# A change to a kernel

A Trainium2 kernel in raw Bass. Each change is traced through the code before it is run; then its result is given, and at the end why.

## The inputs

From the reference program:

~~~python
D_MODEL = 1024
BATCH = 1
SEQ = 1024
DEPTH = 2
GRID_W = 64
CTX_LEN = 256
N_EVEN = (DEPTH + 1) // 2
N_ODD = DEPTH // 2
D_FF = -(-(8 * D_MODEL) // (3 * 256)) * 256
NORM_EPS = 1e-6
D_HY = D_MODEL // 2
HY_ORDER = 2
HY_SHORT = 3
HY_EMB = 33
HY_BANDS = (HY_EMB - 1) // 2
HY_FILTER_ORDER = 64
HY_FAST_DECAY = 0.3
HY_SLOW_DECAY = 1.5
HY_TARGET = 1e-2
MLA_HEADS = 8
MLA_NOPE = 64
MLA_ROPE = 32
MLA_V = 64
MLA_Q_RANK = 384
MLA_KV_RANK = 256
MLA_SCALE = (MLA_NOPE + MLA_ROPE) ** -0.5
ROPE_AXIS = MLA_ROPE // 2
ROPE_BASE = 10000.0
Q_BLOCK = 128
EVEN_IN = (HY_ORDER + 1) * D_HY + MLA_Q_RANK + MLA_KV_RANK + MLA_ROPE
EVEN_MIX = D_HY + MLA_HEADS * MLA_V
D_RNN = 1280
RG_BLOCKS = 10
RG_BW = D_RNN // RG_BLOCKS
RG_CONV = 4
RG_C = 8.0
kernel_name = 'hybrid_hyena_mla_rglru_flow_block'
~~~

The reference program's inputs, by name, type and shape:

~~~text
x: float32 [1, 1024, 1024]
c: float32 [1, 1024]
ctx: float32 [1, 256, 1024]
c_ctx: float32 [1024]
ada_w: float32 [2, 1024, 6144]
ada_b: float32 [2, 6144]
norm1_g: float32 [2, 1024]
norm2_g: float32 [2, 1024]
ffn_w_in: float32 [2, 1024, 5632]
ffn_w_out: float32 [2, 2816, 1024]
ev_w_in: float32 [1, 1024, 2208]
hy_short_w: float32 [1, 3, 1536]
hy_short_b: float32 [1, 1536]
hy_w1: float32 [1, 33, 64]
hy_b1: float32 [1, 64]
hy_w2: float32 [1, 64, 64]
hy_b2: float32 [1, 64]
hy_w3: float32 [1, 64, 1024]
hy_freq: float32 [1, 64]
hy_bias: float32 [1, 2, 512]
mla_q_norm_g: float32 [1, 384]
mla_w_uq: float32 [1, 384, 768]
mla_kv_norm_g: float32 [1, 256]
mla_w_ukv: float32 [1, 256, 1024]
mla_qk_g_q: float32 [1, 96]
mla_qk_g_k: float32 [1, 96]
ev_w_out: float32 [1, 1024, 1024]
rg_w_in: float32 [1, 1024, 2560]
rg_conv_w: float32 [1, 4, 1280]
rg_conv_b: float32 [1, 1280]
rg_w_a: float32 [1, 2, 10, 128, 128]
rg_b_a: float32 [1, 2, 1280]
rg_w_x: float32 [1, 2, 10, 128, 128]
rg_b_x: float32 [1, 2, 1280]
rg_lambda: float32 [1, 2, 1280]
rg_w_out: float32 [1, 1280, 1024]
~~~

## The kernel

This version passes the check below. Parts that the changes do not touch are left out, as marked.

~~~python
import math
from contextlib import ExitStack, contextmanager
import numpy as np
import concourse.bass as bass
from concourse import mybir
F32 = mybir.dt.float32
F32R = mybir.dt.float32r
ACT = mybir.ActivationFunctionType
ALU = mybir.AluOpType
AX_X = mybir.AxisListType.X
P = 128
D = 1024
KT = D // P
LAT, CTX = 1024, 256
T = LAT + CTX
NT = T // P
EPS = 1e-6
# ... lines 18 to 21 left out
D_HY = 512
CT = D_HY // P
Q_RANK, KV_RANK, ROPE = 384, 256, 32
NOPE, VD, HEADS = 64, 64, 8
QD = NOPE + ROPE
LT = (Q_RANK + KV_RANK) // P
# ... lines 28 to 51 left out
SS0 = 2000
WS = KT * P
W0 = SS0 + T
S0 = W0 + 2 * WS
X0 = S0 + 4 * WS
H0 = X0 + KT * T
# ... lines 58 to 87 left out
        self.eng, self.sem, self.n, self.extra = eng, sem, 0, 0
# ... lines 89 to 97 left out
        before = self.n
# ... lines 99 to 111 left out
class Kernel:
    def __init__(self, nc, ctx, dram):
        self.nc, self.ctx, self.d, self.placed, self.past = nc, ctx, dram, {}, []
        self.bank = ctx.enter_context(nc.psum_tensor("bank", [P, 8, BANK], F32))
        self.acc = [self.bank[:, 3 * s:3 * s + 3, :].rearrange("p b n -> p (b n)") for s in range(2)]
        self.w = [self.at(f"w_raw{s}", W0 + s * WS, [P, WS]) for s in range(2)]
        self.w_hi = [self.at(f"w_hi{s}", S0 + 2 * s * WS, [P, WS], F32R) for s in range(2)]
        self.w_lo = [self.at(f"w_lo{s}", S0 + (2 * s + 1) * WS, [P, WS], F32R) for s in range(2)]
        self.x = self.at("x", X0, [P, KT, T])
        self.h_pair = self.at("h_pair", H0, [P, 2, KT, T], F32R)
        self.h_hi, self.h_lo = self.h_pair[:, 0], self.h_pair[:, 1]
        self.ss = self.at("ss", SS0, [P, T])
        self.c = c = {name: self.at("c_" + name, at, [P, n]) for name, (at, n) in CONSTS.items()}
        self.ident, self.ones, self.mods, self.coef = c["ident"], c["ones"], c["mods"], c["coef"]
# ... lines 126 to 135 left out
        self.acc_free = [self.sem(f"sums_read{s}") for s in range(2)]
        self.stat_full, self.ms_ready, self.sd_ready = self.sem("stat_full"), self.sem("ms_ready"), self.sem("sd_ready")
        self.rstd_ready, self.bc_full, self.rr_ready = self.sem("rstd_ready"), self.sem("bc_full"), self.sem("rr_ready")
        self.xr_ready, self.h_ready = self.sem("xr_ready"), self.sem("h_ready")
        self.x_stored = self.sem("x_stored")
        self.x_new, self.sq_ready, self.ss_done = self.sem("x_new"), self.sem("sq_ready"), self.sem("ss_done")
# ... lines 142 to 147 stand in the diff
        assert X0 + 9664 + NT * ROPE <= H0
        self.hy_z = self.at("h_z", R0, [P, CT, T])
        self.hy_gate = self.at("h_gate", H0, [P, CT, T])
        self.hy_spec = self.at("h_spec", H0 + 5120, [P, 14, D_HY])
        self.hy_tf = self.at("h_tf", H0 + 12288, [P, TAB])
        self.hy_landed, self.hy_spec_in, self.hy_gate_in = self.sem("y_landed"), self.sem("y_spec_in"), self.sem("y_gate_in")
        home = {"hi": (8, 9, 0, 1, 4, 5, 6, 7), "lo": (2, 3, 10, 11, 12, 13, 14, 15)}
        self.ev_hi, self.ev_lo = ([self.at(f"ev_{part}{kk}", H0 + n * T, [P, T], F32R) for kk, n in enumerate(home[part])]
                                  for part in ("hi", "lo"))
        self.ev_z_hi, self.ev_z_lo, self.ev_z_ctx = self.sem("ev_z_hi"), self.sem("ev_z_ready"), self.sem("ev_z_ctx")
        self.zt_full, self.zt_read = self.sem("y_ztf"), self.sem("y_ztr")
        CH = D_HY // 2
        self.hy_in, self.hy_gates = (self.hy_gate, self.hy_z), (self.hy_z, self.hy_gate)
        self.hy_zt = [[self.at(f"h_zt{o}{h}", at, [P, M_LAT, CH]) for h, at in enumerate(places)]
                      for o, places in enumerate(((R0, H0 + 17792), (X0 + 7168, H0 + 18304)))]
        self.hy_xh = [[self.at(f"h_xh{o}{h}", at, [P, 12, CH]) for h, at in enumerate(places)]
                      for o, places in enumerate(((SS0, H0 + 14720), (X0, X0 + 14 * CH)))]
        self.hy_bt = [[self.at(f"h_bt{o}{h}", at, [P, 10, CH]) for h, at in enumerate(places)]
                      for o, places in enumerate(((R0 + 2048, R0 + 2048), (S0, H0 + 14720)))]
# ... lines 167 to 172 stand in the diff
            self.placed[key] = self.nc.alloc_sbuf_tensor_at(name, shape, dt, offset=BASE + 4 * word)
        return self.placed[key]
    def sem(self, name):
        return self.ctx.enter_context(self.nc.semaphore(name))
    def stage_sem(self, name):
        made = self.nc.alloc_semaphore(name=name)
        self.past.append(made)
        return made
# ... lines 181 to 197 left out
def full(use):
    return use + 2
def split_hi(k, e, s, pair, sem, count):
    e.wait_ge(k.w_full[s], pair * 16 + 16)
    e.wait_ge(sem, count)
    e.activation(k.w_hi[s][:, :], k.w[s][:, :], ACT.Copy).then_inc(k.split_hi[s], 1)
# ... lines 204 to 207 left out
def product(k, e, s, out, kt, rhs, tokens, at=0, stride=P, first=True, last=True, ready=None, base=0):
    for kk in range(kt):
        if ready:
            e.wait_ge(ready, base + kk + 1)
        hi, lo = rhs(kk)
# ... lines 213 to 220 left out
def first_pair(k, e, pair, use, rhs, tokens, base):
# ... lines 222 to 224 left out
    for kk, s in FIRST_ORDER:
        if s == 0:
            e.wait_ge(k.hi_ready, base + kk + 1)
        hi, lo = rhs(kk)
# ... lines 229 to 244 left out
def spare(k, e, count, bank=0):
# ... lines 246 to 250 left out
class Norm:
    def __init__(self, k, n, ss=None, rr_at=R0 + T):
        self.ss = ss or k.ss
# ... lines 254 to 284 left out
    def invert(self, k, e):
        t = self.tiles
        e.wait_ge(k.stat_full, self.n + 1)
        e.tensor_scalar(k.stat[:, 0:t], k.bank[:, 6, 0:t], 1.0 / D, EPS, ALU.mult, ALU.add).then_inc(k.ms_ready, 1)
        e.wait_ge(k.sd_ready, self.n + 1)
        e.reciprocal(k.rstd[:, 0:t], k.stat[:, 0:t]).then_inc(k.rstd_ready, 1)
    def apply(self, k, e):
        def low(kk):
            e.wait_ge(k.hi_ready, self.h_base + kk + 1)
            for who, a, b in self.people:
                ins = e.scalar_tensor_tensor(
                    out=k.h_lo[:, kk, a:b], in0=self.xr[:, kk % 2, a:b], scalar=k.coef_b(self.n, who, kk),
                    in1=k.h_hi[:, kk, a:b].bitcast(F32), op0=ALU.add, op1=ALU.subtract)
            ins.then_inc(k.h_ready, 1)
        for kk in range(KT):
# ... lines 300 to 316 left out
    def invert_root(self, k, e):
        t, n = self.tiles, self.n
        e.wait_ge(k.ms_ready, n + 1)
        e.activation(k.stat[:, 0:t], k.stat[:, 0:t], ACT.Sqrt).then_inc(k.sd_ready, 1)
    def copy_spread(self, k, e):
        for c, (c0, m) in enumerate(self.chunks):
            e.wait_ge(k.bc_full, self.bcs + c + 1)
            e.activation(self.rr[:, c0:c0 + m], k.bank[:, 7 - c % 2, 0:m], ACT.Copy).then_inc(k.rr_ready, 1)
    def modulate(self, k, e):
        n = self.n
        for kk in range(KT):
# ... lines 328 to 331 left out
ADA_FIRST = 2 * KT
ADA_EARLY = 48 - ADA_FIRST
EARLY_BUFS = 4
EARLY_COLUMN_STEPS = 6
class Stream:
    def __init__(self, k):
# ... lines 338 to 340 left out
        self.sums, self.read, self.columns = (k.sem(f"ada_{n}") for n in ("sums", "read", "columns"))
# ... lines 342 to 352 left out
    def products(self, k, e, n):
# ... lines 354 to 356 left out
        if n >= 2:
            e.wait_ge(self.read, n - 1)
        for half in range(2):
# ... lines 360 to 363 left out
        mm.then_inc(self.sums, 1)
    def turn(self, k, e, n):
        e.wait_ge(self.read, n + 1)
        e.matmul(self.turned(k, n), self.row[n % 2][:, :], k.c["pick"][:, :], start=True, stop=True).then_inc(self.columns, 1)
    def copy(self, k, e, n):
        e.wait_ge(self.sums, n + 1)
        if n >= 2:
            e.wait_ge(self.columns, n - 1)
        e.activation(self.row[n % 2][:, :], self.sums_of(k, n), ACT.Copy).then_inc(self.read, 1)
    def scales(self, k, e, steps, n):
        mods = k.mods[:, :].rearrange("p (m w) -> p m w", w=2)
        gain = k.gains[:, n * KT:(n + 1) * KT]
        for who in range(2):
            shift = mods[:, 24 * n:24 * n + 8, who]
            scale = mods[:, 24 * n + 8:24 * n + 16, who]
# ... lines 379 to 381 left out
    def first_columns(self, k, e, steps):
        part = k.mods[:, :].rearrange("p (m w) -> p m w", w=2)[:, 0:ADA_FIRST, :]
        bias = k.ada_b[:, 0:ADA_FIRST].unsqueeze(2).to_broadcast([P, ADA_FIRST, 2])
        steps(e.tensor_tensor(part, part, bias, ALU.add))
        self.scales(k, e, steps, 0)
    def early_columns(self, k, e, steps):
# ... lines 388 to 390 left out
        bias = k.ada_b[:, ADA_FIRST:48].unsqueeze(2).to_broadcast([P, ADA_EARLY, 2])
# ... lines 392 to 394 left out
        steps = Steps(e, self.column_steps)
        steps.n = EARLY_COLUMN_STEPS
# ... lines 397 to 402 left out
        for n, who, at in ((2, 0, 0), (2, 1, 0), (3, 0, 24)):
# ... lines 404 to 407 left out
def butterfly_lat(e, steps, x, y, t):
    def add(o, a, b, lag=0):
# ... lines 410 to 413 left out
        steps(e.scalar_tensor_tensor(out=o, in0=a, scalar=c, in1=b, op0=ALU.mult, op1=op), lag)
    def scale(o, a, c, lag=0):
# ... lines 416 to 446 left out
    steps(e.scalar_tensor_tensor(out=y[:, 1], in0=x[:, 1], scalar=-0.5, in1=x[:, 0], op0=ALU.mult, op1=ALU.add))
# ... lines 448 to 471 left out
def prologue(k):
# ... lines 473 to 479 left out
    sq = k.at("sq_first", R0, [P, KT, T])
    ss = k.at("ss_first", R0 + KT * T, [P, T])
# ... lines 482 to 498 left out
    with nc.Block() as block:
        @block.sync
        def _(e):
# ... lines 502 to 509 left out
            e.dma_start(k.c["pick"][:, :], d["pick"]).then_inc(vectors_landed, 16)
            e.dma_start(k.ones[:, :], d["ones"]).then_inc(ones_landed, 16)
            e.dma_start(k.ident[:, :], d["ident"]).then_inc(ones_landed, 16)
# ... lines 513 to 520 left out
        def _(e):
            for s in range(2):
                e.sem_inc(k.acc_free[s], 1)
                e.sem_inc(k.acc_full[s], 1)
# ... lines 525 to 551 left out
        def _(e):
            setup = Steps(e, decay_steps)
            steps = Steps(e, steps_sem)
            def reduce_angle(n):
                sums = k.acc[0]
# ... lines 557 to 580 left out
            e.tensor_tensor(ss[:, :], sq[:, 0, :], sq[:, 4, :], ALU.add).then_inc(ss_ready, 1)
# ... lines 582 to 588 left out
        def _(e):
# ... lines 590 to 595 left out
            e.activation(sp[:, 20:40], sp[:, 0:20], ACT.Exp, scale=-1.0).then_inc(acts, 1)
            def square(kk):
                e.wait_ge(x_landed, 16)
                e.activation(sq[:, kk, :], k.x[:, kk, :], ACT.Square).then_inc(x_sq, 1)
# ... lines 600 to 620 left out
            e.activation(k.mods[:, 0:2 * ADA_FIRST], k.bank[:, 3, 0:2 * ADA_FIRST], ACT.Copy).then_inc(mods_read, 1)
        @block.gpsimd
        def _(e):
            e.memset(k.silu_c[:, :], 0.0).then_inc(padded, 1)
            for kk in range(1, KT // 2):
# ... lines 626 to 628 left out
                e.tensor_tensor(sq[:, 0, :], sq[:, 0, :], sq[:, kk, :], ALU.add).then_inc(part_done, 1)
            e.sem_inc(k.sq_ready, KT)
            e.sem_inc(k.ss_done, KT)
# ... lines 632 to 639 left out
        for kk in ((4, 5, 6, 7) if i == 2 else (1, 3, 5, 7)):
# ... lines 641 to 644 left out
        at = [(b, kk) for kk in range(4, KT)] + [(b + 1, kk) for kk in (3, 4)]
        for m in range(tiles):
            events[at[m]].append(("tile", p, m))
        at = [(b + 2, kk) for kk in range(2, KT)] + [(b + 3, kk) for kk in (1, 2, 3)]
# ... lines 649 to 652 left out
def even_in(k):
    nc, d, ph = k.nc, k.d, PH["ev_in"]
    norm, ada = k.norm0, k.ada
    lat = k.at("lat", R0, [P, LT, T])
    rope = k.at("rope", R0 + 6400, [P, T])
    uc = k.at("uc", R0 + 7680, [P, 2, T])
    CH = D_HY // 2
# ... lines 660 to 675 left out
    ITEMS, CONV = 2 * ph.pairs, 12
# ... lines 677 to 693 left out
    with nc.Block() as block:
# ... lines 695 to 708 left out
        def _(e):
            def filter_inputs(p):
                order, half = FILTER_PASSES[p]
                cols = slice(order * D_HY + half * CH, order * D_HY + (half + 1) * CH)
                e.dma_start(win[:, :, :], d["window"][:, :, half * CH:(half + 1) * CH]).then_inc(pass_landed, 16)
                for c in range(2):
                    e.dma_start(w3[64 * c:64 * c + HID_F, :], d["hy_w3"][:, cols]).then_inc(pass_landed, 16)
                e.dma_start(bias_row[0:1, :], d["hy_bias"][:, cols]).then_inc(pass_landed, 16)
            e.sem_inc(uc_free, 2)
# ... lines 718 to 720 left out
            for i in range(CONV):
# ... lines 722 to 724 left out
                e.sem_inc(uc_free, 1)
# ... lines 726 to 731 left out
        def _(e):
            def tile(i):
# ... lines 734 to 736 left out
                for kk in range(KT):
                    hi, lo = k.rhs_h(kk)
# ... lines 739 to 769 left out
            def spectrum(p, g):
# ... lines 771 to 777 left out
                x, spread = (xh, SPREAD_LAT[r]) if part == "lat" else (xh_ctx, SPREAD_CTX[r])
# ... lines 779 to 781 left out
            for i in range(2, ITEMS):
                tile(i)
        @block.scalar
        def _(e):
            def copy_spectrum(p, g):
                order, half = FILTER_PASSES[p]
                chans = slice(half * CH, (half + 1) * CH)
# ... lines 789 to 792 left out
                out = (spec if part == "lat" else spec_ctx)[:, 2 * pos:2 * pos + 2, :]
                e.activation(out, k.bank[:, 7, :].rearrange("p (n c) -> p n c", n=2), ACT.Copy).then_inc(spec_read, 1)
                if g == NP - 1:
                    e.wait_ge(spec_read, NP * (p + 1))
                    e.dma_start(d["spec_lat"][order][:, :, chans], spec[:, :, :]).then_inc(spec_stored, 16)
                    e.dma_start(d["spec_ctx"][order][:, :, chans], spec_ctx[:, :, :]).then_inc(spec_stored, 16)
            norm.modulate(k, e)
            for i in range(ITEMS):
# ... lines 801 to 806 stand in the diff
                    e.activation(uc[:, s, :], k.acc[s][:, 0:T], ACT.Identity, scale=taps[:, i, 1:2],
                                 bias=k.hy_b[:, i:i + 1]).then_inc(centre, 1)
                elif i < CONV + LT:
                    if i == CONV:
                        e.wait_ge(hw_ready, NM * len(FILTER_PASSES))
                    if i == CONV + 2:
                        e.wait_ge(xh_ready, 2 * len(FILTER_PASSES))
                        e.wait_ge(spec_stored, 32 * len(FILTER_PASSES))
                    e.activation(lat[:, i - CONV, :], k.acc[s][:, 0:T], ACT.Copy).then_inc(k.acc_free[s], 1)
                else:
                    e.activation(rope[0:ROPE, :], k.acc[s][0:ROPE, 0:T], ACT.Copy).then_inc(k.acc_free[s], 1)
                for kk in range(KT if 1 <= i < ITEMS - 1 else 0):
                    for kind, *which in EVENTS[i + 1, kk]:
                        if kind == "spread":
                            q, = which
                            e.wait_ge(c_spread, q + 1)
                            e.activation(c_row[:, q, :], k.bank[:, 6, :], ACT.Copy).then_inc(c_copied, 1)
# ... lines 824 to 826 left out
        def _(e):
            steps = Steps(e, steps_sem)
            def weigh(p, m):
                first, count = TILES[m]
                tiles = slice(first, first + count)
# ... lines 832 to 834 left out
            def butterflies(p):
# ... lines 836 to 844 left out
                e.sem_inc(xh_ready, 1)
                butterfly_lat(e, steps, hw[:, 0:M_LAT], xh, spec[:, 0:10])
                e.sem_inc(xh_ready, 1)
            def row_sums(n):
# ... lines 849 to 857 left out
                e.sem_inc(early_used, 1)
            norm.apply(k, e)
            for i in range(ITEMS):
# ... lines 861 to 863 left out
                if i < CONV:
                    e.wait_ge(centre, i + 1)
                    n = 0
                    for a, b in ((0, LAT), (LAT, T)):
                        for tap, lo, hi, sh in ((0, a + 1, b, -1), (2, a, b - 1, 1)):
                            ins = e.scalar_tensor_tensor(
                                out=uc[:, s, lo:hi], in0=k.acc[s][:, lo + sh:hi + sh],
                                scalar=taps[:, i, tap:tap + 1], in1=uc[:, s, lo:hi], op0=ALU.mult, op1=ALU.add)
# ... lines 872 to 877 left out
                    e.sem_inc(done, 1)
                for kk in range(KT if 1 <= i < ITEMS - 1 else 0):
                    for kind, *which in EVENTS[i + 1, kk]:
                        if kind == "rows":
                            row_sums(*which)
                        if kind == "tile":
                            p, m = which
                            weigh(p, m)
                            if m == NM - 1:
                                butterflies(p)
# ... lines 888 to 893 stand in the diff
        e.dma_start(t[:, :, :], d[name]).then_inc(k.m_landed, 16)
    e.dma_start(k.gq[:, :], d["gq"]).then_inc(k.m_landed, 16)
    e.dma_start(k.gk[:, :], d["gk"]).then_inc(k.m_landed, 16)
    e.dma_start(k.cos[:, :, :], d["cos"]).then_inc(k.m_landed, 16)
def fold_gains(k, e):
    e.wait_ge(k.m_landed, 80)
    for kk in range(3):
# ... lines 901 to 906 stand in the diff
    rope = k.at("rope", R0 + 6400, [P, T])
# ... lines 908 to 938 stand in the diff
    two = lambda a: a.rearrange("p (b h) c -> p b h c", b=2)
    turned = lambda s, half: k.bank[0:QD, 4 * s + 2 * half:4 * s + 2 * half + 2, :].rearrange("p b (h c) -> p b h c", c=P)
    tokens = lambda a, t: a[0:QD, :, t * P:(t + 1) * P].rearrange("p (b h) c -> p b h c", b=2)
    with nc.Block() as block:
        @block.sync
        def _(e):
            e.dma_start(sin[:, :, :], d["sin"]).then_inc(sin_landed, 16)
            e.dma_start(gain[0:QD, :], d["head_gain"]).then_inc(sin_landed, 16)
# ... lines 947 to 952 stand in the diff
                e.tensor_tensor(sqc[:, s, 0:4:3, :], sqc[:, s, 0:4:3, :], sqc[:, s, 1:5:3, :], ALU.add).then_inc(sq_added, 1)
                e.wait_ge(sq_added, 2 * t + 1)
                e.tensor_tensor(sqc[:, s, 0, :], sqc[:, s, 0, :], sqc[:, s, 2, :], ALU.add).then_inc(sq_added, 1)
        @block.tensor
        def _(e):
            def products(t):
# ... lines 959 to 975 stand in the diff
                mm.then_inc(sums, 1)
# ... lines 977 to 983 stand in the diff
                for h in range(HEADS):
# ... lines 985 to 991 stand in the diff
                turn(t - 1)
            turn(NT - 1)
        @block.scalar
        def _(e):
            def square(t):
                if t >= 2:
                    e.wait_ge(sums, t - 1)
                e.activation(sqc[:, t % 2, :, :], lat[:, :, t * P:(t + 1) * P], ACT.Square).then_inc(sq_ready, 1)
            def queries_out(t):
                e.wait_ge(trq_full, t + 1)
                e.activation(tokens(qT, t), turned(t % 2, 0), ACT.Copy, scale=gain[0:QD, 0:1]).then_inc(q_out, 1)
# ... lines 1003 to 1034 stand in the diff
            for a in range(2):
                for g in range(2):
                    c = 16 * g + 8 * a
# ... lines 1038 to 1084 stand in the diff
    qT = k.at("qT", H0 + 10240, [P, HEADS, T])
    v = k.at("v", X0, [P, NT, HEADS * VD])
    k_hi, k_lo, q_hi, q_lo = ([k.at(f"a_{name}{n}", at + m * T, [P, T], F32R) for n, at in enumerate((R0, X0 + 5120))]
                              for m, name in enumerate(("khi", "klo", "qhi", "qlo")))
    acc = k.at("a_psum", R0 + 5120, [P, 2, 2, BANK])
    ctx_raw = k.at("a_ctx_raw", R0 + 7168, [P, CTX])
    ctx_ri = k.at("a_ctx_ri", R0 + 7424, [P, CTX])
    mx = k.at("a_mx", R0 + 7680, [P, 2, 16], F32R)
    ident_r = k.at("a_ident", R0 + 7712, [P, P], F32R)
    assert R0 + 7840 <= ATT0
    DEPTH = 7
    pT = k.at("probsT", S0, [P, DEPTH, BANK])
    rs = k.at("a_rs", S0 + DEPTH * BANK, [P, BANK])
    attT = k.at("attT", ATT0, [P, 4, T])
    hi_ready, lo_ready, edges = k.stage_sem("a_hi"), k.stage_sem("a_lo"), k.stage_sem("a_edges")
    s_full, mx_done, slot_full, slot_read = k.stage_sem("a_scores"), k.stage_sem("a_max"), k.stage_sem("a_slot"), k.stage_sem("a_slot_read")
    pv_done, ri_ready, att_done, sum_done = (k.stage_sem("a_" + n) for n in ("pv", "ri", "att", "psum"))
    exp_loaded, first_hi = k.stage_sem("a_exp"), k.stage_sem("a_first_hi")
    ci_ready, ctx_done, turn_steps = k.stage_sem("a_ci"), k.stage_sem("a_ctx"), k.stage_sem("a_turn_steps")
# ... lines 1104 to 1116 left out
    def slots(own_row, unit, sums, row, context, turn=None):
# ... lines 1118 to 1142 left out
    with nc.Block() as block:
# ... lines 1144 to 1153 left out
        def _(e):
            def high(h):
                if h >= 2:
                    e.wait_ge(slot_full, unit_slot[(h - 1) * UNITS - 1] + 1)
                e.tensor_copy(k_hi[h % 2][0:QD, :], kT[0:QD, h, :]).then_inc(hi_ready, 1)
                e.tensor_copy(q_hi[h % 2][0:QD, :], qT[0:QD, h, :]).then_inc(hi_ready, 1)
            e.tensor_copy(q_hi[0][0:QD, :], qT[0:QD, 0, :]).then_inc(hi_ready, 2)
            e.tensor_copy(ident_r[:, :], k.ident[:, :]).then_inc(edges, 1)
# ... lines 1162 to 1177 left out
        def _(e):
            def scores(h, j):
# ... lines 1180 to 1182 left out
                if h or j >= 8:
                    e.wait_ge(mx_done, h * NT + j)
# ... lines 1185 to 1195 left out
            def spread(h, p):
                e.wait_ge(mx_done, h * NT + 2 * p + 2 if h or p == 4 else 8)
# ... lines 1198 to 1275 left out
        def _(e):
            def maximum(h, j):
                e.wait_ge(s_full, h * NT + j + 1)
                e.reduce_max(mx[:, h % 2, j:j + 1], score_sums(h, j)[:, 0:T if j < 8 else CTX], AX_X).then_inc(mx_done, 1)
# ... lines 1280 to 1287 left out
            def invert(h, c):
                e.wait_ge(slot_read, sum_slot[h] + 1)
                part = rs[:, c * CTX:(c + 1) * CTX]
                e.reciprocal(part, part).then_inc(ri_ready, 1)
            def scale(h, c):
                e.wait_ge(ri_ready, 2 * h + 2)
                e.wait_ge(pv_done, (h + 1) * NT)
# ... lines 1295 to 1297 left out
            def invert_ctx(h):
                e.wait_ge(slot_read, ctx_slot[h] + 1)
                e.reciprocal(ctx_ri[0:64, :], ctx_raw[64:128, :]).then_inc(ci_ready, 1)
# ... lines 1301 to 1320 left out
            e.tensor_copy(k_hi[0][0:QD, :], kT[0:QD, 0, :]).then_inc(first_hi, 1)
# ... lines 1322 to 1371 left out
        def _(e):
            def row(h, p):
                slot = row_slot[h, p]
                e.wait_ge(slot_full, slot + 1)
                e.activation(q_hi[h % 2][96:97, 256 * p:256 * (p + 1)], k.bank[96:97, slot_bank(slot), 0:256], ACT.Copy,
                             scale=-1.0).then_inc(slot_read, 1)
            def exps(u):
# ... lines 1379 to 1381 left out
                if old >= 0 and old % UNITS < 20:
                    e.wait_ge(pv_done, old // UNITS * NT + old % UNITS // 2 + 1)
# ... lines 1384 to 1388 left out
            def context(h):
# ... lines 1390 to 1393 left out
                e.activation(ctx_raw[:, :], k.bank[:, slot_bank(slot), 0:CTX], ACT.Copy).then_inc(slot_read, 1)
            def row_sums(h):
# ... lines 1396 to 1399 left out
                e.activation(rs[:, :], k.bank[:, slot_bank(slot), :], ACT.Copy).then_inc(slot_read, 1)
            row96 = lambda a: a[96:97, :].rearrange("p (b n) -> p b n", n=P)
            ones = k.ones[96:97, :].unsqueeze(1).to_broadcast([1, NT, P])
            for n in range(2):
                e.activation(row96(k_hi[n]), ones, ACT.Copy).then_inc(edges, 1)
                e.activation(row96(k_lo[n]), ones, ACT.Copy, scale=0.0).then_inc(edges, 1)
                e.activation(row96(q_lo[n]), ones, ACT.Copy, scale=0.0).then_inc(edges, 1)
# ... lines 1407 to 1410 left out
def out_pass(k, e, s, kk, w, x, first=False, last=False, chunks=CHUNKS[T]):
    for c, m in chunks:
        mm = e.matmul(k.acc[s][:, c:c + m], w[s][:, kk * P:(kk + 1) * P], x[kk][:, c:c + m], start=first, stop=last)
    return mm
def out_ahead(k, e, yr_read, sums):
    ph = PH["ev_out"]
    for s in range(2):
        e.wait_ge(k.split_hi[s], ph.w0 + 1)
        e.wait_ge(k.acc_free[s], ph.a0 + 1)
        e.wait_ge(yr_read, 2 * sums)
        for n, kk in enumerate(EV_ORDER[0:6]):
# ... lines 1422 to 1425 left out
        for n, kk in enumerate(EV_ORDER[0:6]):
# ... lines 1427 to 1429 left out
        for kk in EV_ORDER[4:6]:
            for w in (k.w_hi, k.w_lo):
                out_pass(k, e, s, kk, w, k.ev_hi, chunks=[(LAT, CTX)])
def turn_pair(k, e, order, h, m, bank):
    CH = D_HY // 2
# ... lines 1435 to 1469 left out
def hyena(k):
    nc, d = k.nc, k.d
    CH = D_HY // 2
# ... lines 1473 to 1506 left out
    sums = lambda h: k.bank[:, 4 * h:4 * h + 3, :].rearrange("p b n -> p (b n)")
    with nc.Block() as block:
# ... lines 1509 to 1630 left out
        def _(e):
# ... lines 1632 to 1636 left out
            def product_terms(order, part, h, pos):
# ... lines 1638 to 1641 left out
                hr, hi = (table[:, 2 * pos + n, h * CH:(h + 1) * CH] for n in range(2))
# ... lines 1643 to 1713 left out
            for order in range(2):
# ... lines 1715 to 1719 left out
                for pos in range(NL):
                    read = product_terms(order, "lat", 0, pos)
# ... lines 1722 to 1726 left out
                for pos in range(NL):
                    read = product_terms(order, "lat", 1, pos)
                e.wait_ge(sp_read, read)
                e.wait_ge(spec_in, 32 + 32 * order)
                for pos in range(2):
                    for h in range(2):
                        read = product_terms(order, "ctx", h, pos)
# ... lines 1734 to 1782 left out
def even_out(k):
# ... lines 1784 to 1789 left out
    sq = k.at("sq_ev", R0 + CT * T, [P, 2, T])
    source = lambda kk: z[:, kk, :] if kk < CT else attT[:, kk - CT, :]
    rows = gate_rows(k, 0, 2)
    with nc.Block() as block:
# ... lines 1794 to 1804 left out
        def _(e):
            def high(s, kk):
                e.wait_ge(k.ev_z_hi, EV_ORDER.index(kk) + 1)
                out_pass(k, e, s, kk, k.w_hi, k.ev_hi)
                out_pass(k, e, s, kk, k.w_lo, k.ev_hi)
            def low(s, kk):
                n = EV_ORDER.index(kk)
                e.wait_ge(k.ev_z_lo, n + 1)
                mm = out_pass(k, e, s, kk, k.w_hi, k.ev_lo, last=(n == KT - 1))
                if n == KT - 1:
                    mm.then_inc(k.acc_full[s], 1)
# ... lines 1816 to 1877 left out
        self.half = h = self.tokens // 2
        self.banks, self.cols = (1, h) if h <= BANK else (2, h // 2)
# ... lines 1880 to 1891 left out
        at = R0 + room + 3 * WS
# ... lines 1893 to 1915 left out
def ffn_by_seven(k, layer):
# ... lines 1917 to 1932 left out
    sq = k.at("sq_ffn", R0, [P, 2, T])
    rows = gate_rows(k, layer, 5)
    half = KT // 2
    sem = lambda name: (k.sem if last else k.stage_sem)(f"f{layer}_{name}")
# ... lines 1937 to 1962 left out
    with nc.Block() as block:
# ... lines 1964 to 2033 left out
        def _(e):
            norm.tensor(k, e)
            def three(pieces, c1, s, hi, lo, r, ready=None):
                for n, (w, x) in enumerate(((k.w_hi[s], hi), (k.w_lo[s], hi), (k.w_hi[s], lo))):
                    if ready and n == 2:
                        e.wait_ge(*ready)
                    for half_pieces, h in pieces:
                        for out, c in half_pieces:
                            mm = e.matmul(out, w[:, c1:c1 + P], x[h][:, c:c + f.cols], start=(r == 0 and n == 0),
                                          stop=(r == KT - 1 and n == 2))
                return mm
# ... lines 2045 to 2132 left out
        def _(e):
# ... lines 2134 to 2150 left out
            def t_hi(j, kk):
                e.wait_ge(t_sum, {T3: KH, T2: KH, T1: 3 * KH, T4: 3 * KH}[j] + kk + 1)
                if j == T3:
                    for p, a, b in segments(1):
                        ins = e.activation(f.q_hi[j][:, kk, a - H:b - H], f.q_raw[j][:, kk, a - H:b - H], ACT.Identity,
                                           bias=col(step_bias, p, kk))
# ... lines 2157 to 2255 left out
        def _(e):
# ... lines 2257 to 2271 left out
            def scale(r):
# ... lines 2273 to 2498 left out
def rg_lru(k):
# ... lines 2500 to 2518 left out
    bias = k.rg_ba[:, :].rearrange("p (n g) -> p n g", g=4)
# ... lines 2520 to 2522 left out
    w1, a1, base, half = ph_out.w0, ph_out.a0, k.sqs, RT // 2
# ... lines 2524 to 2528 left out
    sq = k.at("sq_rg", R0 + KT * LAT, [P, 2, LAT])
# ... lines 2530 to 2535 left out
    with nc.Block() as block:
# ... lines 2537 to 2577 left out
        def _(e):
# ... lines 2579 to 2604 left out
            def high(t, b):
                e.wait_ge(y_hi_done, b + 1)
                one(t, b, 0, y_hi, first=(b == 0))
                one(t, b, 1, y_hi)
            def low(t, b):
                e.wait_ge(y_lo_done, b + 1)
                return one(t, b, 0, y_lo, last=(b == RT - 1))
# ... lines 2612 to 2638 left out
        def _(e):
# ... lines 2640 to 2644 left out
            def branches(i):
                e.wait_ge(k.acc_full[0], full(i * 3 + a0))
                e.activation(xc[:, :], k.acc[0][:, 0:T], ACT.Identity, scale=taps[:, i, 2:3],
                             bias=k.rg_b[:, bass.ds(i, 1)]).then_inc(centre, 1)
# ... lines 2649 to 2700 left out
        def _(e):
# ... lines 2702 to 2704 left out
            def convolution(i):
                e.wait_ge(centre, i + 1)
                n = 0
                for tap, sh in ((0, -2), (1, -1), (3, 1)):
                    for lo0, hi0 in ((0, LAT), (LAT, T)):
                        lo, hi = lo0 + max(0, -sh), hi0 - max(0, sh)
# ... lines 2711 to 2796 left out
def _tables():
    t0, q = np.arange(P)[:, None], np.arange(P)[None, :]
    fwd, inv = [], []
    for r in ORDER_LAT:
        ang = 2.0 * np.pi * (t0 * q / P + r * t0 / N_LAT)
        c, s = np.cos(ang), np.sin(ang)
        two = 1.0 if r in (0, 6) else 2.0
# ... lines 2804 to 2813 left out
        kk = np.arange(length, dtype=np.float32)
# ... lines 2815 to 2818 left out
        half = length // 2
# ... lines 2820 to 2824 left out
def _rope_tables():
# ... lines 2826 to 2828 left out
    cos, sin = np.ones((T, ROPE), np.float32), np.zeros((T, ROPE), np.float32)
# ... lines 2830 to 2837 left out
    kk, mm = w.shape
# ... lines 2839 to 2846 left out
def layout(inp):
# ... lines 2848 to 2892 left out
    o["pick"] = np.ascontiguousarray(np.tile(np.eye(32, 2, dtype=np.float32), (4, 1)))
# ... lines 2894 to 2915 left out
~~~

## The check

Each version is built for the chip and then run in the instruction-level simulator with its race detector on. The run must end, and the outputs must be finite and agree with the reference within bounds. A version can fail by a data race, a semaphore race, a deadlock, NaN or inf, wrong values, a read of memory that it has not written, or a refusal by the build. The simulator fills memory that was never written with NaN and refuses most reads of bytes that still belong to an earlier tile.

## Change 1, to the kernel above

~~~diff
--- before.py
+++ after.py
@@ -142,6 +142,11 @@
         self.sqs = 0
         self.wq = self.at("wq", X0 + 5120, [P, 3, HEADS * QD])
         self.wkv = self.at("wkv", X0 + 7424, [P, 2, HEADS * (NOPE + VD)])
+        self.wq_lo = self.at("wq_lo", X0 + 5120, [P, 3, HEADS * QD], F32R)
+        self.wkv_lo = self.at("wkv_lo", X0 + 7424, [P, 2, HEADS * (NOPE + VD)], F32R)
+        self.wq_hi = self.at("wq_hi", SS0, [P, 3, HEADS * QD], F32R)
+        self.wkv_hi = self.at("wkv_hi", SS0 + 2304, [P, 2, HEADS * (NOPE + VD)], F32R)
+        assert SS0 + 2304 + 2048 <= S0 + WS
         self.gq = self.at("gq", X0 + 9472, [P, QD])
         self.gk = self.at("gk", X0 + 9568, [P, QD])
         self.cos = self.at("cos", X0 + 9664, [P, NT, ROPE])
@@ -167,6 +172,7 @@
         assert SS0 + 12 * CH <= S0 and 2048 + 10 * CH <= CT * T and 14720 + 12 * CH <= 17792
         self.hy_v_in, self.xh_ready, self.sp_full = self.sem("y_v_in"), self.sem("y_xh"), self.sem("y_spf")
         self.m_landed, self.m_folded = self.sem("m_landed"), self.sem("m_folded")
+        self.m_hi, self.m_lo = self.sem("m_hi"), self.sem("m_lo")
     def at(self, name, word, shape, dt=F32):
         key = (word, tuple(shape), str(dt))
         if key not in self.placed:
@@ -801,6 +807,8 @@
                 s, pair = i % 2, i // 2
                 if pair + 1 < ph.pairs:
                     split_hi(k, e, s, w0 + pair + 1, k.acc_full[s], full(a0 + pair))
+                if i == ITEMS - 1:
+                    projections_hi(k, e)
                 e.wait_ge(k.acc_full[s], full(a0 + pair))
                 if i < CONV:
                     e.wait_ge(uc_free, i + 1)
@@ -888,6 +896,7 @@
                 if i + 2 == ITEMS:
                     ada.early_columns(k, e, Steps(e, ada.column_steps))
             fold_gains(k, e)
+            projections_lo(k, e)
 def latent_inputs(k, e):
     d = k.d
     for t, name in ((k.wq, "w_uq"), (k.wkv, "w_ukv")):
@@ -901,6 +910,20 @@
         e.tensor_scalar(k.wq[:, kk, :], k.wq[:, kk, :], k.g_lat[:, kk:kk + 1], None, ALU.mult).then_inc(k.m_folded, 1)
     for kk in range(2):
         e.tensor_scalar(k.wkv[:, kk, :], k.wkv[:, kk, :], k.g_lat[:, 3 + kk:4 + kk], None, ALU.mult).then_inc(k.m_folded, 1)
+def projections_hi(k, e):
+    for kk in range(3):
+        e.wait_ge(k.m_folded, kk + 1)
+        e.activation(k.wq_hi[:, kk, :], k.wq[:, kk, :], ACT.Copy).then_inc(k.m_hi, 1)
+    for kk in range(2):
+        e.wait_ge(k.m_folded, kk + 4)
+        e.activation(k.wkv_hi[:, kk, :], k.wkv[:, kk, :], ACT.Copy).then_inc(k.m_hi, 1)
+def projections_lo(k, e):
+    for kk in range(3):
+        e.wait_ge(k.m_hi, kk + 1)
+        e.tensor_tensor(k.wq_lo[:, kk, :], k.wq[:, kk, :], k.wq_hi[:, kk, :].bitcast(F32), ALU.subtract).then_inc(k.m_lo, 1)
+    for kk in range(2):
+        e.wait_ge(k.m_hi, kk + 4)
+        e.tensor_tensor(k.wkv_lo[:, kk, :], k.wkv[:, kk, :], k.wkv_hi[:, kk, :].bitcast(F32), ALU.subtract).then_inc(k.m_lo, 1)
 def latents(k):
     nc, d = k.nc, k.d
     lat = k.at("lat", R0, [P, LT, T])
@@ -908,31 +931,38 @@
     kT = k.at("kT", H0, [P, HEADS, T])
     qT = k.at("qT", H0 + 10240, [P, HEADS, T])
     v = k.at("v", X0, [P, NT, HEADS * VD])
-    wq, wkv, gq, gk, cos = k.wq, k.wkv, k.gq, k.gk, k.cos
+    gq, gk, cos = k.gq, k.gk, k.cos
+    lat_hi, lat_lo = k.at("lat_hi", H0, [P, HEADS, T], F32R), k.at("lat_lo", H0 + 10240, [P, HEADS, T], F32R)
+    hi_done, lo_done = k.stage_sem("m_lat_hi"), k.stage_sem("m_lat_lo")
     sin = k.at("sin", R0 + 7680, [P, NT, ROPE])
-    sqc = k.at("sqc", S0, [P, 2, LT, P])
+    sqc = k.at("sqc", S0 + WS, [P, 2, LT, P])
     at = R0 + 8000
     assert at + 4488 <= END
     qb = k.at("qb", at, [P, 2, HEADS, QD])
     kb = k.at("kb", at + 1536, [P, 2, HEADS, QD])
     sqq = k.at("sqq", at + 3072, [P, HEADS, QD])
     sqk = k.at("sqk", at + 3840, [P, HEADS, NOPE])
-    sqr = k.at("sqr", at + 4352, [P, ROPE])
-    krow = k.at("krow", at + 4384, [P, 1, ROPE])
-    kout = k.at("kout", at + 4416, [P, 1, ROPE])
+    krow = k.at("krow", S0 + WS + 1280, [P, NT, ROPE])
+    kout = k.at("kout", S0 + WS + 2176, [P, NT, ROPE])
+    kr_tmp = k.at("kr_tmp", S0 + WS + 2176 + NT * ROPE, [P, NT, ROPE])
+    kr_st = k.at("kr_st", at + 4352, [P, 16])
+    assert WS + 2176 + 2 * NT * ROPE <= 4 * WS
+    kr_full, kr_sq, kr_ms, kr_sd, kr_read, eps_set = (k.stage_sem("m_kr_" + n) for n in ("full", "sq", "ms", "sd", "read", "eps"))
     st = k.at("st", at + 4448, [P, 8])
     ss = k.at("hs", at + 4456, [P, 32])
-    t1 = k.at("rot1", S0 + 1280, [P, HEADS, ROPE])
-    t2 = k.at("rot2", S0 + 1536, [P, HEADS, ROPE])
+    t1 = k.at("rot1", S0 + WS + 1280, [P, HEADS, ROPE])
+    t2 = k.at("rot2", S0 + WS + 1536, [P, HEADS, ROPE])
     sin_landed, sq_ready, sq_added = k.stage_sem("m_sin"), k.stage_sem("m_sq"), k.stage_sem("m_sq_added")
     cos_q = k.at("cos_q", at + 4488, [P, NT, ROPE])
-    sin_q = k.at("sin_q", S0 + 1792, [P, NT, ROPE])
-    gain = k.at("head_gain", S0 + 2112, [P, 2])
+    sin_q = k.at("sin_q", S0 + WS + 1792, [P, NT, ROPE])
+    gain = k.at("head_gain", S0 + WS + 2112, [P, 2])
     assert at + 4488 + NT * ROPE <= END
     sums, trq_full, trk_full = k.stage_sem("m_sums"), k.stage_sem("m_trq"), k.stage_sem("m_trk")
     ms, sd, banks_read, hss, hsd, tok = (k.stage_sem("m_" + n) for n in ("ms", "sd", "banks_read", "hss", "hsd", "tok"))
     q_out, k_out = k.stage_sem("m_q_out"), k.stage_sem("m_k_out")
     steps_sem = k.stage_sem("m_steps")
+    eps = st[:, 6:7]
+    kr = k.bank[:, 7, 0:NT * ROPE].rearrange("p (t c) -> p t c", c=ROPE)
     HH = HEADS // 2
     qps = lambda s: k.bank[:, 4 * s:4 * s + 2, 0:HH * QD].rearrange("p b (h c) -> p b h c", c=QD)
     kvps = lambda s: k.bank[:, 4 * s + 2:4 * s + 4, :].rearrange("p b (h c) -> p b h c", c=NOPE + VD)
@@ -947,6 +977,7 @@
             e.wait_ge(sin_landed, 32)
         @block.gpsimd
         def _(e):
+            e.memset(eps, EPS).then_inc(eps_set, 1)
             for t in range(NT):
                 s = t % 2
                 e.wait_ge(sq_ready, t + 1)
@@ -959,17 +990,22 @@
                 s, cols = t % 2, slice(t * P, (t + 1) * P)
                 if t >= 2:
                     e.wait_ge(q_out, t - 1)
+                e.wait_ge(lo_done, t + 1)
+                three = lambda kk, hi, lo: ((lat_hi[:, kk, cols], hi), (lat_hi[:, kk, cols], lo), (lat_lo[:, kk, cols], hi))
                 for half in range(2):
                     for kk in range(3):
-                        e.matmul(k.bank[:, 4 * s + half, 0:HH * QD], lat[:, kk, cols],
-                                 wq[:, kk, half * HH * QD:(half + 1) * HH * QD], start=(kk == 0), stop=(kk == 2))
+                        for n, (x, w) in enumerate(three(kk, k.wq_hi, k.wq_lo)):
+                            e.matmul(k.bank[:, 4 * s + half, 0:HH * QD], x, w[:, kk, half * HH * QD:(half + 1) * HH * QD],
+                                     start=(kk == 0 and n == 0), stop=(kk == 2 and n == 2))
                 if t >= 2:
                     e.wait_ge(k_out, t - 1)
+                if t == 1:
+                    e.wait_ge(kr_read, 1)
                 for half in range(2):
                     for kk in range(2):
-                        e.matmul(k.bank[:, 4 * s + 2 + half, :], lat[:, 3 + kk, cols],
-                                 wkv[:, kk, half * 512:(half + 1) * 512], start=(kk == 0), stop=(kk == 1))
-                e.transpose(k.bank[:, 4 * s + 1, 384:384 + ROPE], rope[0:ROPE, cols], k.ident[0:ROPE, 0:ROPE])
+                        for n, (x, w) in enumerate(three(3 + kk, k.wkv_hi, k.wkv_lo)):
+                            e.matmul(k.bank[:, 4 * s + 2 + half, :], x, w[:, kk, half * 512:(half + 1) * 512],
+                                     start=(kk == 0 and n == 0), stop=(kk == 1 and n == 2))
                 e.wait_ge(sq_added, 2 * t + 2)
                 for kk, c in ((0, 384), (3, 386)):
                     mm = e.matmul(k.bank[:, 4 * s, c:c + 1], sqc[:, s, kk, :], k.ones[:, 0:1], start=True, stop=True)
@@ -977,7 +1013,7 @@
             def turn(t):
                 s = t % 2
                 e.wait_ge(tok, t + 1)
-                e.wait_ge(banks_read, t * 4 + 4)
+                e.wait_ge(banks_read, t * 3 + 3)
                 for h in range(HEADS):
                     mm = e.transpose(k.bank[0:QD, 4 * s + h // 4, (h % 4) * P:(h % 4 + 1) * P], qb[:, s, h, :], k.ident[:, :])
                 mm.then_inc(trq_full, 1)
@@ -985,7 +1021,10 @@
                     mm = e.transpose(k.bank[0:QD, 4 * s + 2 + h // 4, (h % 4) * P:(h % 4 + 1) * P], kb[:, s, h, :],
                                      k.ident[:, :])
                 mm.then_inc(trk_full, 1)
-            e.wait_ge(k.m_folded, 5)
+            for t in range(NT):
+                mm = e.transpose(kr[:, t, :], rope[0:ROPE, t * P:(t + 1) * P], k.ident[0:ROPE, 0:ROPE])
+            mm.then_inc(kr_full, 1)
+            e.wait_ge(k.m_lo, 5)
             products(0)
             for t in range(1, NT):
                 products(t)
@@ -1003,32 +1042,53 @@
             def keys_out(t):
                 e.wait_ge(trk_full, t + 1)
                 e.activation(tokens(kT, t), turned(t % 2, 1), ACT.Copy, scale=gain[0:QD, 1:2]).then_inc(k_out, 1)
+            def high(t):
+                cols = slice(t * P, (t + 1) * P)
+                e.activation(lat_hi[:, 0:LT, cols], lat[:, :, cols], ACT.Copy).then_inc(hi_done, 1)
+            high(0)
             square(0)
+            high(1)
             square(1)
+            e.wait_ge(kr_full, 1)
+            e.activation(kr_tmp[:, :, :], kr, ACT.Square).then_inc(kr_sq, 1)
+            high(2)
+            e.wait_ge(eps_set, 1)
+            e.wait_ge(kr_ms, 1)
+            e.activation(kr_st[:, 0:NT], kr_st[:, 0:NT], ACT.Sqrt, scale=1.0 / ROPE, bias=eps).then_inc(kr_sd, 1)
             e.wait_ge(sin_landed, 32)
             for t in range(NT):
                 s = t % 2
-                e.wait_ge(ms, t + 1)
-                e.activation(st[:, 2:4], st[:, 0:2], ACT.Sqrt).then_inc(sd, 1)
+                e.wait_ge(sums, t + 1)
+                e.activation(st[:, 2:3], k.bank[:, 4 * s, 384:385], ACT.Sqrt, scale=1.0 / Q_RANK, bias=eps).then_inc(ms, 1)
+                e.activation(st[:, 3:4], k.bank[:, 4 * s, 386:387], ACT.Sqrt, scale=1.0 / KV_RANK, bias=eps).then_inc(sd, 1)
+                e.wait_ge(hss, t * 2 + 1)
+                e.activation(two(sqq[:, :, :]), qps(s), ACT.Square, scale=st[:, 4:5]).then_inc(banks_read, 1)
                 if t:
                     queries_out(t - 1)
-                e.wait_ge(hss, t * 2 + 1)
-                e.activation(two(sqq[:, :, :]), qps(s), ACT.Square, scale=st[:, 4:5]).then_inc(banks_read, 1)
                 e.activation(two(sqk[:, :, :]), kvps(s)[:, :, :, 0:NOPE], ACT.Square, scale=st[:, 5:6]).then_inc(banks_read, 1)
-                e.activation(sqr[:, :], k.bank[:, 4 * s + 1, 384:384 + ROPE], ACT.Square).then_inc(banks_read, 1)
                 if t:
                     keys_out(t - 1)
                 e.activation(v[:, t, :].rearrange("p (b h c) -> p b h c", b=2, c=VD), kvps(s)[:, :, :, NOPE:],
                              ACT.Copy, scale=st[:, 5:6]).then_inc(banks_read, 1)
                 e.wait_ge(hss, t * 2 + 2)
-                e.activation(ss[:, 0:25], ss[:, 0:25], ACT.Sqrt).then_inc(hsd, 1)
+                e.activation(ss[:, 0:16], ss[:, 0:16], ACT.Sqrt, scale=1.0 / NOPE, bias=eps).then_inc(hsd, 1)
+                e.activation(ss[:, 16:24], ss[:, 16:24], ACT.Sqrt, scale=1.0 / ROPE, bias=eps).then_inc(hsd, 1)
                 if t + 2 < NT:
                     square(t + 2)
+                if t + 3 < NT:
+                    high(t + 3)
             queries_out(NT - 1)
             keys_out(NT - 1)
         @block.vector
         def _(e):
             steps = Steps(e, steps_sem)
+            def low(t):
+                cols = slice(t * P, (t + 1) * P)
+                e.wait_ge(hi_done, t + 1)
+                e.tensor_tensor(lat_lo[:, 0:LT, cols], lat[:, :, cols], lat_hi[:, 0:LT, cols].bitcast(F32), ALU.subtract
+                                ).then_inc(lo_done, 1)
+            low(0)
+            low(1)
             e.wait_ge(sin_landed, 32)
             gain_r = gq[:, NOPE:QD].unsqueeze(1).to_broadcast([P, NT, ROPE])
             steps(e.tensor_tensor(cos_q[:, :, :], cos[:, :, :], gain_r, ALU.mult))
@@ -1038,47 +1098,51 @@
                     other = gq[:, NOPE + 16 * g + 8 * (1 - a):NOPE + 16 * g + 8 * (1 - a) + 8]
                     steps(e.tensor_tensor(sin_q[:, :, c:c + 8], sin[:, :, c:c + 8],
                                           other.unsqueeze(1).to_broadcast([P, NT, 8]), ALU.mult))
+            e.wait_ge(kr_sq, 1)
+            e.tensor_reduce(kr_st[:, 0:NT], kr_tmp[:, :, :], AX_X, ALU.add).then_inc(kr_ms, 1)
+            e.wait_ge(kr_sd, 1)
+            steps(e.reciprocal(kr_st[:, 0:NT], kr_st[:, 0:NT]))
+            steps(e.tensor_tensor(krow[:, :, :], kr, kr_st[:, 0:NT].unsqueeze(2).to_broadcast([P, NT, ROPE]), ALU.mult))
+            e.sem_inc(kr_read, 1)
+            steps(e.tensor_tensor(krow[:, :, :], krow[:, :, :], gk[:, NOPE:QD].unsqueeze(1).to_broadcast([P, NT, ROPE]), ALU.mult))
+            steps(e.tensor_tensor(kout[:, :, :], krow[:, :, :], cos[:, :, :], ALU.mult))
+            for a in range(2):
+                for g in range(2):
+                    c, other = 16 * g + 8 * a, 16 * g + 8 * (1 - a)
+                    steps(e.tensor_tensor(kr_tmp[:, :, c:c + 8], krow[:, :, other:other + 8], sin[:, :, c:c + 8], ALU.mult))
+            steps(e.tensor_tensor(kout[:, :, :], kout[:, :, :], kr_tmp[:, :, :], ALU.add))
             for t in range(NT):
                 s = t % 2
-                q, kk_, kr = qb[:, s, :, :], kb[:, s, :, :], k.bank[:, 4 * s + 1, 384:384 + ROPE]
-                e.wait_ge(sums, t + 1)
-                steps(e.tensor_scalar(st[:, 0:1], k.bank[:, 4 * s, 384:385], 1.0 / Q_RANK, EPS, ALU.mult, ALU.add))
-                e.tensor_scalar(st[:, 1:2], k.bank[:, 4 * s, 386:387], 1.0 / KV_RANK, EPS, ALU.mult, ALU.add).then_inc(ms, 1)
+                q, kk_ = qb[:, s, :, :], kb[:, s, :, :]
+                e.wait_ge(ms, t + 1)
                 e.wait_ge(sd, t + 1)
                 e.reciprocal(st[:, 4:6], st[:, 2:4]).then_inc(hss, 1)
+                if t + 2 < NT:
+                    low(t + 2)
                 e.wait_ge(hss, t * 2 + 1)
-                e.wait_ge(banks_read, t * 4 + 1)
+                e.wait_ge(banks_read, t * 3 + 1)
                 steps(e.tensor_reduce(ss[:, 0:8], sqq[:, :, 0:NOPE], AX_X, ALU.add), 1)
-                steps(e.tensor_reduce(ss[:, 16:24], sqq[:, :, NOPE:QD], AX_X, ALU.add), 2)
-                e.wait_ge(banks_read, t * 4 + 2)
-                steps(e.tensor_reduce(ss[:, 8:16], sqk[:, :, :], AX_X, ALU.add), 3)
-                e.wait_ge(banks_read, t * 4 + 3)
-                steps(e.tensor_reduce(ss[:, 24:25], sqr[:, :], AX_X, ALU.add), 1)
-                steps(e.tensor_scalar(ss[:, 0:16], ss[:, 0:16], 1.0 / NOPE, EPS, ALU.mult, ALU.add), 1)
-                e.tensor_scalar(ss[:, 16:25], ss[:, 16:25], 1.0 / ROPE, EPS, ALU.mult, ALU.add).then_inc(hss, 1)
-                e.wait_ge(hsd, t + 1)
-                steps(e.reciprocal(ss[:, 0:25], ss[:, 0:25]))
+                steps(e.tensor_reduce(ss[:, 16:24], sqq[:, :, NOPE:QD], AX_X, ALU.add), 1)
+                steps(e.tensor_copy(kk_[:, :, NOPE:QD], kout[:, t:t + 1, :].to_broadcast([P, HEADS, ROPE])))
+                e.wait_ge(banks_read, t * 3 + 2)
+                e.tensor_reduce(ss[:, 8:16], sqk[:, :, :], AX_X, ALU.add).then_inc(hss, 1)
+                e.wait_ge(hsd, 2 * t + 2)
+                steps(e.reciprocal(ss[:, 0:24], ss[:, 0:24]))
+                steps(e.tensor_scalar(ss[:, 16:24], ss[:, 16:24], st[:, 4:5], None, ALU.mult), 1)
                 steps(e.tensor_scalar(ss[:, 0:8], ss[:, 0:8], st[:, 4:5], None, ALU.mult), 1)
-                steps(e.tensor_scalar(ss[:, 16:24], ss[:, 16:24], st[:, 4:5], None, ALU.mult), 2)
                 steps(e.tensor_scalar(ss[:, 8:16], ss[:, 8:16], st[:, 5:6], None, ALU.mult), 2)
                 bc = lambda a, n: a.rearrange("p (b h) -> p b h", b=2).unsqueeze(3).to_broadcast([P, 2, HH, n])
-                steps(e.tensor_tensor(two(q[:, :, 0:NOPE]), qps(s)[:, :, :, 0:NOPE], bc(ss[:, 0:8], NOPE), ALU.mult), 2)
                 steps(e.tensor_tensor(two(q[:, :, NOPE:QD]), qps(s)[:, :, :, NOPE:QD], bc(ss[:, 16:24], ROPE), ALU.mult), 2)
-                steps(e.tensor_tensor(two(kk_[:, :, 0:NOPE]), kvps(s)[:, :, :, 0:NOPE], bc(ss[:, 8:16], NOPE), ALU.mult), 3)
-                steps(e.scalar_tensor_tensor(out=krow[:, 0, :], in0=kr, scalar=ss[:, 24:25], in1=gk[:, NOPE:QD],
-                                             op0=ALU.mult, op1=ALU.mult), 2)
-                for x, out, tmp1, tmp2, n, cs, sn in (
-                        (q[:, :, NOPE:QD], q[:, :, NOPE:QD], t1[:, :, :], t2[:, :, :], HEADS, cos_q, sin_q),
-                        (krow[:, :, :], kout[:, :, :], t1[:, 0:1, :], t2[:, 0:1, :], 1, cos, sin)):
-                    co = cs[:, t, :].unsqueeze(1).to_broadcast([P, n, ROPE])
-                    steps(e.tensor_tensor(tmp1, x, co, ALU.mult), 1)
-                    for a in range(2):
-                        pick = lambda y, b: y.rearrange("p h (g c) -> p h g c", g=2)[:, :, :, 8 * b:8 * b + 8]
-                        si = sn[:, t, :].rearrange("p (g c) -> p g c", g=2)[:, :, 8 * a:8 * a + 8]
-                        steps(e.tensor_tensor(pick(tmp2, a), pick(x, 1 - a),
-                                              si.unsqueeze(1).to_broadcast([P, n, 2, 8]), ALU.mult), 2 - 2 * a)
-                    steps(e.tensor_tensor(out, tmp1, tmp2, ALU.add))
-                e.tensor_copy(kk_[:, :, NOPE:QD], kout[:, :, :].to_broadcast([P, HEADS, ROPE])).then_inc(tok, 1)
+                steps(e.tensor_tensor(two(q[:, :, 0:NOPE]), qps(s)[:, :, :, 0:NOPE], bc(ss[:, 0:8], NOPE), ALU.mult), 1)
+                x, cs, sn = q[:, :, NOPE:QD], cos_q, sin_q
+                steps(e.tensor_tensor(t1[:, :, :], x, cs[:, t, :].unsqueeze(1).to_broadcast([P, HEADS, ROPE]), ALU.mult), 1)
+                for a in range(2):
+                    pick = lambda y, b: y.rearrange("p h (g c) -> p h g c", g=2)[:, :, :, 8 * b:8 * b + 8]
+                    si = sn[:, t, :].rearrange("p (g c) -> p g c", g=2)[:, :, 8 * a:8 * a + 8]
+                    steps(e.tensor_tensor(pick(t2[:, :, :], a), pick(x, 1 - a),
+                                          si.unsqueeze(1).to_broadcast([P, HEADS, 2, 8]), ALU.mult), 1)
+                steps(e.tensor_tensor(two(kk_[:, :, 0:NOPE]), kvps(s)[:, :, :, 0:NOPE], bc(ss[:, 8:16], NOPE), ALU.mult), 1)
+                e.tensor_tensor(x, t1[:, :, :], t2[:, :, :], ALU.add).then_inc(tok, 1)
 def attention(k):
     nc, d = k.nc, k.d
     kT = k.at("kT", H0, [P, HEADS, T])
~~~

### Trace

1. Hunks in order.
 - `__init__`: F32R views `wq_lo`, `wkv_lo` over `wq`, `wkv`; new `wq_hi` at SS0 and `wkv_hi` at SS0+2304; semaphores `m_hi`, `m_lo`.
 - `even_in` scalar: `projections_hi` at i == ITEMS-1. Vector: `projections_lo` after `fold_gains`.
 - `latents` placement: `lat_hi` and `lat_lo` over kT and qT; scratch moved up by WS; `krow`, `kout`, `kr_tmp`, `kr_st` for all tokens; `eps` in `st[:, 6:7]`; `kr` in PSUM bank 7; eight stage semaphores.
 - gpsimd: memset of `eps`.
 - PE: three-term F32R products, waits on `lo_done`, `kr_read`, `m_lo`; rope transposes moved in front; `banks_read` now 3 per tile.
 - Scalar: `high`, key-rope statistics, Sqrt reading PSUM, new order. Vector: `low`, key rope done once, reordered steps.

2. Addresses in words: SS0=2000, W0=3280, S0=5328, X0=9424, H0=19664. `wq_hi` is 2000..4304: the `ss` range and `w_raw0`. `wkv_hi` is 4304..6352: kk=0 exactly `w_raw1` (4304..5328), kk=1 exactly `w_hi0` (5328..6352). The assert compares 6352 with 6352 and holds.

3. Does `projections_hi` overwrite weights still in use? 12 + 5 + 1 items give ITEMS=18, pairs=9; the call is at i=17, s=1, pair=8. `w_hi0` and `w_raw0` were last used by item 16, whose `acc_full[0]` the scalar engine waited for in its i=16 trip. `w_raw1` is read by the scalar's own split at i=15 and by the low split. Each write waits `m_folded`, incremented by vector code placed after its whole item loop. The low split's lines are left out; if on vector, they precede the fold. Item 17 still reads `w_hi1` and `w_lo1`, at S0+2048 and up, untouched.

4. Can the scalar wait at i=17 deadlock? `fold_gains` needs vector to leave its loop and `m_landed` to reach 80 (five DMAs, 16 each). Vector's events run only for i < ITEMS-1, and the scalar's matching events precede its i=17. Vector trips with i >= CONV show no wait on scalar's item 17. The issue point of `latent_inputs` is left out; no printed line makes it depend on scalar's last item.

5. In-place `wq_lo`: `projections_lo` waits `m_hi` kk+1 (kk+4 for wkv), so the high copy has been read out of `wq`, and that copy had itself waited for the fold. Output and in0 coincide element for element. PE waits `m_lo` 5, which covers `m_hi` too.

6. Are weights prefetched into W0 during `latents`? Half 0 of `hy_xh` order 0 sits at SS0..5072, across `w_raw`, so the later hyena stage treats that range as scratch as well. No printed prefetch conflicts.

7. Scratch from S0+WS: `sqc` 0..1280, t1 1280..1536, t2 ..1792, `sin_q` ..2112, `gain` 2112..2114, `kout` 2176..2496, `kr_tmp` 2496..2816, inside 3072. `krow` 1280..1600 lies over t1 and t2. Its last reads are the sin products before the tile loop, on the engine that later writes t1, with a lag-0 step between. `kr_st` ends at at+4368, before `st` at at+4448.

8. `lat_hi` shares kT's bytes. `keys_out(t)` writes columns of tile t only, after `trk_full` t+1, which PE raises in `turn(t)`, after `products(t)`. `low(t)` read `lat_hi` tile t before `lo_done` t+1, which PE awaited. qT and `lat_lo` follow the same chain through `trq_full`. `high(t+3)` writes other columns; both tensors have row stride T.

9. Bank 7: the ten rope transposes write columns 0..320. Scalar squares them after `kr_full`; vector reads them after `kr_sq`. `kr_read` follows a lag-0 step. PE's first other write to bank 7 is the kv product of t=1, which waits `kr_read`; t=0 uses banks 0..3. The Trainium skill's PSUM page counts even two reading engines in one bank and quadrant as a collision; the two reads here are ordered by `kr_sq`.

10. Prelude cycle? Scalar: high(0), square(0), high(1), square(1), `kr_full` (PE transposes without waits), high(2), `eps_set`, `kr_ms`. Vector: low(0), low(1), `sin_landed`, `kr_sq`, reduce, `kr_sd`. No cycle.

11. Loop, t=0: `sums` 1, then `ms` 1 and `sd` 1; the reciprocal gives `hss` 1; low(2) needs `hi_done` 3 from high(2). t=5: low(7) needs `hi_done` 8, high(7) being at the end of scalar trip 4. t=9: no high or low; `banks_read` 28, 29, 30; `turn(9)` waits 9*3+3=30. `hss` reaches 2t+2 and `hsd` 2t+2 (two Sqrts). `queries_out(t-1)` after the first Square needs `turn(t-1)`, hence `banks_read` 3t, already given.

12. Lags. Steps' body is left out; the old sequence fits a wait after issue for all but `lag`. Tile loop: two reduces at lag 1, then the `kout` copy at lag 0, so ss[0:8] and ss[16:24] are complete before the reduce that raises `hss`. Scalings: 16:24, then 0:8 at lag 1 finishes 16:24, then 8:16 at lag 2. The q-rope product uses 16:24 (done) and at lag 2 finishes 0:8. q-nope at lag 1 finishes q-rope and 8:16. t1 reads q-rope (done); the t2 halves at lag 1 finish t1 and the first half; k-nope at lag 1 finishes the second. The last add has its inputs.

13. `tok` is raised by that add while k-nope may not have been waited for. Does `turn` read kb too early? The skill's PSUM page calls VectorE's queue strict FIFO, which concerns issue. The passing `low` in `Norm.apply` has the same shape: two vector writes, increment on the second only. This pair carries some risk but matches an ordering the check accepted.

14. kb's rope columns are written earlier in the trip than before. `ms` t+1 follows `sums` t+1, and PE issues `products(t)` after `turn(t-2)`, which read that slot. The Trainium skill states that matmuls complete in program order, so this closes.

15. Operands and values: F32R on both matmul sides, each written as F32R by scalar or vector; 384 and 512 columns fit one bank. The `eps` bias is a [P,1] operand, set by gpsimd and awaited. Scales 1/Q_RANK, 1/KV_RANK, 1/NOPE, 1/ROPE match the removed constants. The rotation picks the same halves. The three-term split drops only low×low. `start` and `stop` mark one group per bank; the statistic matmuls come after it closes, as before.

16. Ranking: no certain fault. The riskiest new access is `wkv_hi` over `w_raw1` and `w_hi0`, closed by `e.wait_ge(k.m_folded, kk + 4)` together with the earlier `acc_full[0]` wait. Remaining doubt is the k-nope write under `tok` and the left-out issue point of `latent_inputs`. A pass is expected.

Verdict before the run: it passes the check (chance of passing: 80 in 100).

### Result

The version passed the check. It also gave the right result on a Trainium2 chip.

## Why change 1 passed

A near version failed with a data race:

~~~text
RaceCondition: Single-core race (core 0)
READ(hs_3801) without proper synchronization with prior op WRITE(hs_3801) which is DVE instruction #455, but this READ is only synchronized with DVE instructions through #454.
Prior Instruction I-4641 : DVE TensorScalarPtr wait:S[m_steps]>=18 out=[dt.float32@hs_3801_set+16:[[32, 128], [1, 8]]] in=[dt.float32@hs_3801_set+16:[[32, 128], [1, 8]], dt.float32@st_3800_set+4:[[8, 128], [1, 1]]] op0=AluOpType.mult reverse0=False op1=AluOpType.bypass reverse1=False apply_transpose=False is_tensor_scalar_addr=False is_scalar_tensor_tensor=False is_tensor_tensor_scan=False negate_second_output=False  update:S[m_steps]++1
[cut]
~~~

From that version to this one:

~~~diff
--- before.py
+++ after.py
@@ -1129,9 +1129,9 @@
                 e.wait_ge(hsd, 2 * t + 2)
                 steps(e.reciprocal(ss[:, 0:24], ss[:, 0:24]))
+                steps(e.tensor_scalar(ss[:, 16:24], ss[:, 16:24], st[:, 4:5], None, ALU.mult), 1)
                 steps(e.tensor_scalar(ss[:, 0:8], ss[:, 0:8], st[:, 4:5], None, ALU.mult), 1)
-                steps(e.tensor_scalar(ss[:, 16:24], ss[:, 16:24], st[:, 4:5], None, ALU.mult), 2)
                 steps(e.tensor_scalar(ss[:, 8:16], ss[:, 8:16], st[:, 5:6], None, ALU.mult), 2)
                 bc = lambda a, n: a.rearrange("p (b h) -> p b h", b=2).unsqueeze(3).to_broadcast([P, 2, HH, n])
-                steps(e.tensor_tensor(two(q[:, :, NOPE:QD]), qps(s)[:, :, :, NOPE:QD], bc(ss[:, 16:24], ROPE), ALU.mult), 1)
+                steps(e.tensor_tensor(two(q[:, :, NOPE:QD]), qps(s)[:, :, :, NOPE:QD], bc(ss[:, 16:24], ROPE), ALU.mult), 2)
                 steps(e.tensor_tensor(two(q[:, :, 0:NOPE]), qps(s)[:, :, :, 0:NOPE], bc(ss[:, 0:8], NOPE), ALU.mult), 1)
                 x, cs, sn = q[:, :, NOPE:QD], cos_q, sin_q
~~~

The place most easily broken was the hand-set lag of each `steps(...)` call in vector's tile loop. The rule for this loop, which has no drain, fits the message: a read counts as ordered only behind the vector instruction its wait covers. The body of `Steps` is not printed. The message's `wait:S[m_steps]>=18` fits a wait for count minus lag after issue: 14 steps before the loop, then two reduces, the `kout` copy and the reciprocal make 18.

In the near version `ss[:, 0:8]` is step 19, `ss[:, 16:24]` step 20, and `ss[:, 8:16]` step 21 at lag 2, which waits only for 19. The next instruction, likely the `q[:, :, NOPE:QD]` product, reads `ss[:, 16:24]`. The message agrees: write #455 has output `+16`, eight wide, and the read is covered only through #454.

Here `ss[:, 16:24]` is 19, and `steps(e.tensor_scalar(ss[:, 0:8], ...), 1)` is 20 and waits for 19, so the rope product reads finished scales. That product, now at lag 2, is 22 and waits for 20, so `ss[:, 0:8]` is done before the NOPE product. That one is 23 at lag 1 and waits for 22, which covers `ss[:, 8:16]` and the rope product before `t1`. The Trainium skill's Vector page agrees that program order does not make a same-engine read-after-write safe.

The trace in hindsight. Step 12 decided it: "0:8 at lag 1 finishes 16:24", which rests on the swapped order of the two scalings, since the lag of `ss[:, 0:8]` is 1 in both versions. Step 12 rested on the unseen body of `Steps`; the message's `>=18` now fits its reading. Steps 3 and 4 rested on left-out lines for the low split and for where `latent_inputs` is issued; the check reports no race or deadlock there. Step 13's doubt, `tok` raised by the add with the k-nope product not waited for, is settled for the checker; the chip run gave right values but does not prove that order. Step 16 named `wkv_hi` as riskiest, while the near version failed at the lags.

To carry over. When steps whose lag lets later instructions issue early are reordered, number them and check at least, for each read, that the previous step's count minus lag, or another wait before it, reaches the writer of every operand. A swap of two scalings changes which one the same lag covers.
